# A change to a kernel

A Trainium2 kernel in raw Bass. Each change is traced through the code before it is run; then its result is given, and at the end why.

## The inputs

From the reference program:

~~~python
D_MODEL = 2048
BATCH = 1
SEQ = 128
DEPTH = 1
DEC_BATCH = 1
DEC_SEQ = 512
PAST_LEN = 256
GRID_W = 64
N_HEADS = 16
Q_LORA = 512
KV_LORA = 256
D_NOPE = 128
D_ROPE = 64
D_V = 128
ROPE_FREQS = D_ROPE // 4
ROPE_BASE = 10000.0
Q_BLOCK = 128
GM_WIDTH = 2048
GM_GROUPS = 8
GM_GC = GM_WIDTH // GM_GROUPS
CHUNK = 128
N_EXPERTS = 16
D_FF_EXPERT = D_MODEL // 2
EC_FACTOR = 2
IN_SPLITS = (Q_LORA, KV_LORA, D_ROPE, GM_WIDTH, GM_WIDTH, D_MODEL, D_MODEL)
IN_WIDTH = sum(IN_SPLITS)
EPS = 1e-6
kernel_name = "hybrid_mla_gmlp_ec_diffusion_step"
_drawn_inputs = setup_inputs
def setup_inputs(seed: int = 0) -> dict:
    key = jax.random.key(seed)
    ks = jax.random.split(key, 32)
    f = jnp.float32
    nrm = lambda k, shape, s: jax.random.normal(k, shape, f) * s
    L, D, H = DEPTH, D_MODEL, N_HEADS
    return {
        'x_prompt': nrm(ks[0], (BATCH, SEQ, D), 1.0),
        'x_sample': nrm(ks[1], (DEC_BATCH, DEC_SEQ, D), 1.0),
        'c': nrm(ks[2], (DEC_BATCH, D), 1.0),
        'cache_ckv': nrm(ks[3], (DEC_BATCH, L, PAST_LEN, KV_LORA), 1.0),
        'cache_krope': nrm(ks[4], (DEC_BATCH, L, PAST_LEN, D_ROPE), 1.0),
        'c_ctx': nrm(ks[5], (D,), 1.0),
        'g_attn': 1.0 + nrm(ks[6], (L, D), 0.02),
        'g_ffn': 1.0 + nrm(ks[7], (L, D), 0.02),
        'w_ada': nrm(ks[8], (L, D, 6 * D), 0.5 * D ** -0.5),
        'b_ada': nrm(ks[9], (L, 6 * D), 0.02),
        'w_in': nrm(ks[10], (L, D, IN_WIDTH), D ** -0.5),
        'g_qa': 1.0 + nrm(ks[11], (L, Q_LORA), 0.02),
        'w_qb': nrm(ks[12], (L, Q_LORA, H * (D_NOPE + D_ROPE)), Q_LORA ** -0.5),
        'g_kv': 1.0 + nrm(ks[13], (L, KV_LORA), 0.02),
        'w_uk': nrm(ks[14], (L, KV_LORA, H, D_NOPE), KV_LORA ** -0.5),
        'w_uv': nrm(ks[15], (L, KV_LORA, H, D_V), KV_LORA ** -0.5),
        'w_o_mla': nrm(ks[16], (L, H * D_V, D), (H * D_V) ** -0.5),
        'g_sgu': 1.0 + nrm(ks[17], (L, GM_WIDTH), 0.02),
        'w_s': nrm(ks[18], (L, GM_GROUPS, CHUNK, CHUNK), CHUNK ** -0.5),
        'b_s': 1.0 + nrm(ks[19], (L, GM_GROUPS, CHUNK), 0.02),
        'w_o_gm': nrm(ks[20], (L, GM_WIDTH, D), GM_WIDTH ** -0.5),
        'w_out': nrm(ks[21], (L, D, D), D ** -0.5),
        'w_router': nrm(ks[22], (L, D, N_EXPERTS), D ** -0.5),
        'w_e1': nrm(ks[23], (L, N_EXPERTS, D, D_FF_EXPERT), D ** -0.5),
        'w_e3': nrm(ks[24], (L, N_EXPERTS, D, D_FF_EXPERT), D ** -0.5),
        'w_e2': nrm(ks[25], (L, N_EXPERTS, D_FF_EXPERT, D), D_FF_EXPERT ** -0.5),
        'g_final': 1.0 + nrm(ks[26], (D,), 0.02),
    }
def setup_inputs(seed=0):
    import zlib
    import numpy as np
    out = dict(_drawn_inputs(seed))
    spreads = {}
    factors = {'cache_ckv': 8.0,
     'cache_krope': 8.0,
     'g_attn': 2.893,
     'g_ffn': 8.0,
     'g_qa': 8.0,
     'w_qb': 2.703,
     'g_kv': 2.708,
     'w_uk': 3.105,
     'g_sgu': 8.0,
     'b_s': 8.0,
     'g_final': 2.896}
    for name, (base, spread) in spreads.items():
        noise = np.random.default_rng([zlib.crc32(name.encode()), seed]).standard_normal(out[name].shape)
        drawn = base * np.exp(spread * noise) if base else spread * noise
        out[name] = __import__('jax').numpy.asarray(drawn.astype(out[name].dtype))
    for name, factor in factors.items():
        out[name] = (out[name] * factor).astype(out[name].dtype)
    return out
~~~

## The kernel

This version passes the check below. Parts that the changes do not touch are left out, as marked.

~~~python
from contextlib import ExitStack
import numpy as np
import concourse.bass as bass
from concourse import mybir
ALU = mybir.AluOpType
ACT = mybir.ActivationFunctionType
AX = mybir.AxisListType
F32 = mybir.dt.float32
F32R = mybir.dt.float32r
U32 = mybir.dt.uint32
P = 128
D = 2048
KT = D // P
N_CTX, N_LAT = 128, 512
N_TOK = N_CTX + N_LAT
TT = N_TOK // P
# ... lines 17 to 27 left out
NC = 512
KG = 4
PIECE = KG * NC
# ... lines 31 to 38 left out
class Stream:
    def __init__(self, sem, name, n_stage, n_w):
        self.landed = [sem(f"{name}_landed{s}") for s in range(n_stage)]
        self.hi, self.split, self.used = sem(f"{name}_hi"), sem(f"{name}_split"), sem(f"{name}_used")
        self.n_stage, self.n_w = n_stage, n_w
class Map:
    def __init__(self, nc, at):
        self.nc, self.at = nc, at
    def new(self, name, shape, dtype):
        size = 4 * int(np.prod(shape[1:]))
        t = self.nc.alloc_sbuf_tensor_at(name, list(shape), dtype, offset=self.at)
        self.at += (size + 31) // 32 * 32
        assert self.at <= SBUF_TO, (name, self.at)
        return t
# ... lines 53 to 58 left out
    def sem(name):
        made.append(nc.alloc_semaphore(name))
        return made[-1]
    return sem
def load_piece(sp, st, n, slot, dst, src):
    sp.wait_ge(st.split, n + 1)
    sp.dma_start(dst, src).then_inc(st.landed[slot], 16)
def piece_hi(act, st, n, slot, uses, dst, src):
    act.wait_ge(st.landed[slot], 16 * uses)
    act.wait_ge(st.used, n + 1)
    act.activation(dst, src, ACT.Copy).then_inc(st.hi, 1)
def piece_lo(dve, st, n, dst, src, hi):
    dve.wait_ge(st.hi, n + 1)
    dve.tensor_tensor(dst, src, hi.bitcast(F32), ALU.subtract).then_inc(st.split, 1)
def product(pe, out, x_hi, x_lo, w_hi, w_lo, first, last):
    pe.matmul(out, x_hi, w_hi, start=first, stop=False)
    pe.matmul(out, x_hi, w_lo, start=False, stop=False)
    return pe.matmul(out, x_lo, w_hi, start=False, stop=last)
def pool_wait(pool, sem, value, passed):
    pool.wait_ge(sem, value)
    pool.sem_inc(passed, 1)
def x_tile(I, t):
    return I["x_prompt"][0] if t == 0 else I["x_sample"][0, bass.ts(t - 1, P), :]
def dense_piece(pe, st, n, g, wslot, W, x_hi, x_lo, acc, acc_ready, acc_free, evacuated, width=NC):
    pe.wait_ge(st.split, n + 1 + st.n_stage)
    for t in range(TT):
        if g == 0 and evacuated is not None:
            pe.wait_ge(acc_free, evacuated + t + 1)
        for j in range(KG):
            k = KG * g + j
            ins = product(pe, acc[t][:, 0:width], x_hi[:, k, bass.ts(t, P)], x_lo[:, k, bass.ts(t, P)],
                          W.hi[:, wslot, bass.ts(j, width)], W.lo[:, wslot, bass.ts(j, width)], k == 0, k == KT - 1)
        if g == KG - 1 and t < TT - 1:
            ins.then_inc(acc_ready, 1)
    ins.then_inc(st.used, 1)
def wait_acc(engine, st, acc_ready, c, t):
    if t < TT - 1:
        engine.wait_ge(acc_ready, (TT - 1) * c + t + 1)
    else:
        engine.wait_ge(st.used, st.n_w + KG * c + KG)
A1 = 8
def phase_front(nc, M, I, W):
    m = Map(nc, M.phase_at)
    hT_at = m.at
    M.hT_hi = m.new("hT_hi", [P, KT, N_TOK], F32R)
    M.hT_lo = m.new("hT_lo", [P, KT, N_TOK], F32R)
    M.hT_end = m.at
# ... lines 106 to 112 left out
    M.qa = m.new("q_a", [P, TT, Q_LORA], F32)
    M.kvr = m.new("kv_and_rope", [P, TT, KVR], F32)
# ... lines 115 to 131 left out
    N_CH = 2 + 4 * D // NC
# ... lines 133 to 135 left out
    with ExitStack() as ctx:
        sem = phase_semaphores(ctx, nc)
        ps = [ctx.enter_context(nc.psum_tensor(f"i_ps{b}", [P, NC], F32)) for b in range(8)]
        ident0, ident_ok, pack_in, c_sil, c_zero, c_ok, one0, one_ok = (
            sem(n) for n in ("ident0", "ident_ok", "pack_in", "c_sil", "c_zero", "c_ok", "one0", "one_ok"))
        x_in = [sem(f"x_in{b}") for b in range(3)]
# ... lines 142 to 147 left out
        acc_ready, acc_free = sem("in_acc_ready"), sem("in_acc_free")
# ... lines 149 to 160 left out
        def _(sp):
            def load_x(t):
                if t >= 3:
                    sp.wait_ge(x_tr, 4 * (t - 2))
                sp.dma_start(x_row[t % 3][:], x_tile(I, t)).then_inc(x_in[t % 3], 16)
# ... lines 166 to 169 left out
            def load_in(n):
# ... lines 171 to 173 left out
                src = I["w_in_q"][g] if c == 0 else I["w_in_kv"][g] if c == 1 else I["w_in"][c - 2, g]
# ... lines 175 to 202 left out
        def _(pool):
# ... lines 204 to 211 left out
            def mod_store(b):
                pool.wait_ge(b_row, b + 1)
                for j in range(4):
                    c0 = 2 * D + b * D + j * NC
# ... lines 216 to 230 left out
        def _(act):
# ... lines 232 to 238 left out
            def turned(t):
# ... lines 240 to 257 left out
            def evacuate(c):
                func = ACT.Copy if c < 2 else ACT.Gelu_apprx_tanh if c < 2 + 2 * D // NC else ACT.Sigmoid
                for t in range(TT):
# ... lines 261 to 263 left out
                    dst = M.qa[:, t, :] if c == 0 else M.kvr[:, t, :] if c == 1 else ev[:, t, :]
# ... lines 265 to 286 left out
        def _(dve):
# ... lines 288 to 294 left out
            def turned(t):
# ... lines 296 to 299 left out
            def columns(g):
                dve.wait_ge(a_tr, g + 1)
                turn = ps[7][:, 0:2 * P].rearrange("p (h s j r) -> p h s j r", h=2, s=2, j=2)[:, :, :, :, 0:2]
# ... lines 303 to 363 left out
        def _(pe):
            def turn(t):
                pe.wait_ge(x_hat, t + 1)
                for q in range(4):
                    if t:
                        pe.wait_ge(*((ev_act, 2 * (t - 1) + q + 1) if q < 2 else (ev_dve, 2 * (t - 1) + q - 1)))
                    for j in range(4):
                        ins = pe.transpose(ps[q][:, bass.ts(j, P)], x_row[t % 3][:, bass.ts(4 * q + j, P)], M.ident[:])
                    ins.then_inc(x_tr, 1)
            def ada(g, q):
# ... lines 374 to 377 left out
                for i in range(2):
                    k = 2 * q + i
                    for j in range(4):
                        c0 = i * 4 * 2 * P + j * 2 * P
# ... lines 382 to 391 left out
            def dense(c, g, t):
                n, w = KG * c + g, WIDTH[c]
                if t == 0:
                    pe.wait_ge(d_split, n + 1)
                    if c == 0:
                        pe.wait_ge(h_lo, KG * g + KG)
                if g == 0 and c:
                    pe.wait_ge(acc_free, TT * (c - 1) + t + 1)
                for j in range(KG):
                    k = KG * g + j
                    ins = product(pe, ps[t][:, 0:w], M.hT_hi[:, k, bass.ts(t, P)], M.hT_lo[:, k, bass.ts(t, P)],
                                  W.hi[:, n % 2, bass.ts(j, w)], W.lo[:, n % 2, bass.ts(j, w)], k == 0, k == KT - 1)
                if t == TT - 1:
                    ins.then_inc(d_used, 1)
                elif g == KG - 1:
                    ins.then_inc(acc_ready, 1)
# ... lines 408 to 454 left out
def phase_mix(nc, M, I, W, O):
    m = Map(nc, M.phase_at)
    M.qaT_hi, M.qaT_lo = (m.new(f"qaT_{h}", [P, KG, N_TOK], F32R) for h in ("hi", "lo"))
    M.ckvT = m.new("ckvT", [P, 2, N_KEY], F32)
    M.ckvT_hi, M.ckvT_lo = (m.new(f"ckvT_{h}", [P, 2, N_KEY], F32R) for h in ("hi", "lo"))
    M.krT_hi, M.krT_lo = (m.new(f"krT_{h}", [2 * D_ROPE, N_KEY], F32R) for h in ("hi", "lo"))
    M.heads_at = m.at
# ... lines 462 to 482 left out
    turned = [m.new(f"gm_turned{b}", [P, KT, P], F32) for b in range(2)]
    assert m.at <= M.phase_at
    with ExitStack() as ctx:
        sem = phase_semaphores(ctx, nc)
        ps = [ctx.enter_context(nc.psum_tensor(f"x_ps{b}", [P, NC], F32)) for b in range(8)]
# ... lines 488 to 500 left out
        def _(sp):
# ... lines 502 to 513 left out
        def _(pool):
# ... lines 515 to 528 left out
        def _(act):
# ... lines 530 to 571 left out
        def _(dve):
# ... lines 573 to 628 left out
        def _(pe):
# ... lines 630 to 675 left out
def phase_heads(nc, M, I, W):
# ... lines 677 to 694 left out
    with ExitStack() as ctx:
        sem = phase_semaphores(ctx, nc)
        pair = [ctx.enter_context(nc.psum_tensor(f"h_ps{b}", [P, 2, NC], F32)) for b in range(4)]
        raw_in = [sem("hw_in0"), sem("hw_in1")]
        w_hi, w_lo = sem("hw_hi_done"), sem("hw_lo_done")
# ... lines 700 to 706 left out
        def tile(a, u):
            return LT * a + u + 1
# ... lines 709 to 719 left out
        def _(sp):
# ... lines 721 to 737 left out
        def _(act):
            def weights(n):
                b = n % 2
                act.wait_ge(raw_in[b], 16 * (n // 2 + 1))
                if n >= 2:
                    act.wait_ge(pk, n - 1)
                act.activation(part_hi[:, b, :], raw[:, b, 0:HW_Q + HW_K], ACT.Copy).then_inc(w_hi, 1)
# ... lines 745 to 750 left out
            def evac_kn(n):
                act.wait_ge(pk, n + 1)
                act.activation(kn[n % 2][0][:].rearrange("p (c n) -> p c n", c=2), pair[0][:, :, 0:N_KEY // 2], ACT.Copy).then_inc(e_hi, 1)
            def evac_v(n):
                act.wait_ge(pv, n + 1)
                act.activation(v[n % 2][0][:, 0:4, :], pair[1][:, 0, :].rearrange("p (t d) -> p t d", t=4), ACT.Copy)
                act.activation(v[n % 2][0][:, 4:KEYT, :], pair[1][:, 1, 0:(KEYT - 4) * P].rearrange("p (t d) -> p t d", d=P), ACT.Copy).then_inc(e_hi, 1)
# ... lines 758 to 763 left out
            def turn_hi(a, u):
# ... lines 765 to 769 left out
                act.activation(pT[0][:, :, bass.ts(u, P)].rearrange("p (c k) q -> p c k q", c=2),
                               lat_scores(u).rearrange("p c (k q) -> p c k q", q=P), ACT.Copy).then_inc(pt_hi, 1)
            def evac_o(a):
# ... lines 773 to 776 left out
                act.activation(o_sb[a % 2][:, N_CTX:], pair[1][:, 0, :], ACT.Copy).then_inc(o_ev, 1)
# ... lines 778 to 809 left out
        def _(dve):
            lo = lambda out, src, hi: dve.tensor_tensor(out, src, hi.bitcast(F32), ALU.subtract)
            def weights(n):
                b = n % 2
                dve.wait_ge(w_hi, n + 1)
                lo(part_lo[:, b, :], raw[:, b, 0:HW_Q + HW_K], part_hi[:, b, :]).then_inc(w_lo, 1)
# ... lines 816 to 819 left out
            def rotate(n):
# ... lines 821 to 823 left out
                for c, (x, y) in enumerate(((0, D_ROPE), (D_ROPE, P))):
                    dve.tensor_tensor(rot[c][:].rearrange("p (c n) -> p c n", c=2), pair[1][x:y, :, 0:N_TOK // 2],
                                      table[x:y, :].rearrange("p (c n) -> p c n", c=2), ALU.mult).then_inc(rot_part, 1)
                dve.wait_ge(rot_part, 2 * n + 2)
                dve.tensor_tensor(rot[0][:], rot[0][:], rot[1][:], ALU.add).then_inc(rot_sum, 1)
            def evac_qr(n):
                dve.wait_ge(e_hi, 4 * n + 2)
                lo(qr[n % 2][D_ROPE:P, :], rot[0][:], qr[n % 2][0:D_ROPE, :]).then_inc(e_lo, 1)
# ... lines 832 to 840 left out
            def top(a, u):
# ... lines 842 to 848 left out
                dve.tensor_scalar(red[:, 1, both], red[:, 0, both], -SM_SCALE, None, ALU.mult).then_inc(neg_ok, 1)
            def divide(a, u):
# ... lines 851 to 856 left out
                dve.tensor_scalar(prob[u % 2][:], prob[u % 2][:], red[:, 3, cols(u)], None, ALU.mult).then_inc(p_ok, 1)
            def turn_lo(a, u):
# ... lines 859 to 862 left out
                lo(part(1), lat_scores(u).rearrange("p c (k q) -> p c k q", q=P), part(0)).then_inc(pt_lo, 1)
# ... lines 864 to 900 left out
        def _(pe):
            def proj_q(n, which):
# ... lines 903 to 911 left out
                c0 = P * which
# ... lines 913 to 959 left out
            def turn(a, u):
                pe.wait_ge(p_ok, tile(a, u))
                if u == 0:
                    pe.transpose(ctx_scores(), prob_c[:], M.ident[:])
                for k in range(LAT_KEYS // P):
                    ins = pe.transpose(pair[2 + u % 2][:, k // 3, bass.ts(k % 3, P)], prob[u % 2][:, bass.ts(k, P)], M.ident[:])
                ins.then_inc(t_done, 1)
            def mix(a):
# ... lines 968 to 970 left out
                product(pe, pair[1][:, 1, 0:N_CTX], v[b][0][:, 0, :], v[b][1][:, 0, :], pTc[0][:], pTc[1][:], True, True)
                for k in range(LAT_KEYS // P):
                    ins = product(pe, pair[1][:, 0, :], v[b][0][:, k + 1, :], v[b][1][:, k + 1, :], pT[0][:, k, :], pT[1][:, k, :],
                                  k == 0, k == LAT_KEYS // P - 1)
                ins.then_inc(o_done, 1)
            proj_q(0, 0)
            proj_q(0, 1)
            proj_k(0)
            proj_v(0)
            for a in range(HEADS):
                ahead = a + 1 < HEADS
                scores(a, 0)
                if a:
                    turn(a - 1, 3)
                if ahead:
                    proj_q(a + 1, 0)
                if a:
                    mix(a - 1)
                scores(a, 1)
                turn(a, 0)
                if ahead:
                    proj_q(a + 1, 1)
                scores(a, 2)
                turn(a, 1)
                if ahead:
                    proj_k(a + 1)
                scores(a, 3)
                turn(a, 2)
                if ahead:
# ... lines 1000 to 1144 stand in the diff
    M.rows = m.new("rows", [SLOTS, EXPERTS], U32)
    M.route_at = m.at
    xr = [m.new(f"r_x{b}", [P, D], F32) for b in range(2)]
    gain = m.new("r_gain", [P, 2, D], F32)
    shift = m.new("r_shift", [P, 2, D], F32)
    g_row = m.new("r_g", [P, D], F32)
    square = m.new("r_square", [P, D], F32)
    hT = [m.new(f"r_hT{b}", [P, KT, P], F32) for b in range(2)]
    w_r = m.new("w_router_sb", [P, KT, EXPERTS], F32)
    st = m.new("r_stats", [P, 4, TT], F32)
    sm = m.new("r_softmax", [P, 4, TT], F32)
    logits = m.new("r_logits", [P, TT, EXPERTS], F32)
    aff = m.new("r_aff", [P, TT, EXPERTS], F32)
    affT = m.new("r_affT", [EXPERTS, N_TOK], F32)
    val = m.new("r_val", [EXPERTS, SLOTS], F32)
    idx = m.new("r_idx", [EXPERTS, SLOTS], U32)
    idx_f = m.new("r_idx_f", [EXPERTS, SLOTS], F32)
    with ExitStack() as ctx:
        sem = phase_semaphores(ctx, nc)
        ps = [ctx.enter_context(nc.psum_tensor(f"r_ps{b}", [P, NC], F32)) for b in range(8)]
        x_in, h_out = [sem("r_x_in0"), sem("r_x_in1")], [sem("r_h_out0"), sem("r_h_out1")]
        rows_in, w_in, zero, zeroed = sem("r_rows_in"), sem("r_w_in"), sem("r_zero"), M.pool_sem("r_zeroed")
        sq, var, std, inv, gain1, gain_ok, scaled, h_ok, h_tr, h_ev, logit, logit_ok, top, neg, ex, ex_inv, aff_ok, aff_tr, aff_ev = (
            sem(f"r_{n}") for n in ("sq", "var", "std", "inv", "gain1", "gain_ok", "scaled", "h_ok", "h_tr", "h_ev", "logit", "logit_ok", "top", "neg",
                                    "ex", "ex_inv", "aff_ok", "aff_tr", "aff_ev"))
        picked, picks, pick_tr, pick_ok = sem("r_picked"), sem("r_picks"), sem("r_pick_tr"), sem("r_pick_ok")
        block = ctx.enter_context(nc.Block())
        @block.sync
        def _(sp):
            sp.dma_start(xr[0][:], M.xn[bass.ts(0, P), :]).then_inc(x_in[0], 16)
            for r in range(2):
                sp.dma_start(gain[:, r, :], M.mod[r:r + 1, 4 * D:5 * D].to_broadcast((P, D))).then_inc(rows_in, 16)
            sp.dma_start(g_row[:], I["g_ffn"].to_broadcast((P, D))).then_inc(rows_in, 16)
            for r in range(2):
                sp.dma_start(shift[:, r, :], M.mod[r:r + 1, 3 * D:4 * D].to_broadcast((P, D))).then_inc(rows_in, 16)
            sp.dma_start(w_r[:], I["w_router"][0].rearrange("(k p) n -> p k n", p=P)).then_inc(w_in, 16)
            for t in range(TT):
                if t + 1 < TT:
# ... lines 1183 to 1185 left out
                    sp.dma_start(xr[(t + 1) % 2][:], M.xn[bass.ts(t + 1, P), :]).then_inc(x_in[(t + 1) % 2], 16)
# ... lines 1187 to 1191 left out
        def _(pool):
# ... lines 1193 to 1198 left out
        def _(act):
            def norm(t):
                act.wait_ge(x_in[t % 2], 16 * (t // 2 + 1))
# ... lines 1202 to 1208 left out
            for t in range(TT):
                if t + 1 < TT:
                    norm(t + 1)
                for q in range(4):
# ... lines 1213 to 1215 left out
                    act.activation(hT[t % 2][:, 4 * q:4 * q + 4, :], ps[q][:].rearrange("p (j n) -> p j n", j=4), ACT.Copy).then_inc(h_ev, 1)
# ... lines 1217 to 1222 left out
        def _(dve):
            def norm(t):
                dve.wait_ge(sq, t + 1)
                dve.tensor_scalar(st[:, 1, t:t + 1], st[:, 0, t:t + 1], 1.0 / D, EPS, ALU.mult, ALU.add).then_inc(var, 1)
# ... lines 1227 to 1229 left out
                if t == 0:
                    dve.wait_ge(rows_in, 80)
                    for r in range(2):
                        dve.scalar_tensor_tensor(gain[:, r, :], gain[:, r, :], 1.0, g_row[:], ALU.add, ALU.mult).then_inc(gain_ok, 1)
                dve.wait_ge(gain_ok, 2)
                dve.scalar_tensor_tensor(xr[t % 2][:], xr[t % 2][:], st[:, 3, t:t + 1], gain[:, min(t, 1), :], ALU.mult, ALU.mult).then_inc(scaled, 1)
                dve.wait_ge(scaled, t + 1)
                dve.tensor_tensor(xr[t % 2][:], xr[t % 2][:], shift[:, min(t, 1), :], ALU.add).then_inc(h_ok, 1)
# ... lines 1238 to 1244 left out
            dve.tensor_scalar(sm[:, 1, :], sm[:, 0, :], -1.0, None, ALU.mult).then_inc(neg, 1)
            for t in range(TT):
# ... lines 1247 to 1249 left out
                dve.tensor_scalar(aff[:, t, :], aff[:, t, :], sm[:, 3, t:t + 1], None, ALU.mult).then_inc(aff_ok, 1)
# ... lines 1251 to 1267 left out
            dve.tensor_scalar(idx_f[:, 0:CAP_LAT], idx_f[:, 0:CAP_LAT], float(N_CTX), None, ALU.add).then_inc(picks, 1)
# ... lines 1269 to 1273 left out
        def _(pe):
            pe.wait_ge(w_in, 16)
# ... lines 1276 to 1291 left out
            for t in range(TT):
                pe.wait_ge(aff_ok, t + 1)
                out = ps[6][0:EXPERTS, 0:P] if t == 0 else ps[5][0:EXPERTS, bass.ts(t - 1, P)]
                pe.transpose(out, aff[:, t, :], M.ident[:]).then_inc(aff_tr, 1)
            pe.wait_ge(picks, 1)
            pe.transpose(ps[7][0:SLOTS, 0:EXPERTS], val[:], M.ident[0:EXPERTS, 0:EXPERTS])
            pe.transpose(ps[7][0:SLOTS, EXPERTS:2 * EXPERTS], idx_f[:], M.ident[0:EXPERTS, 0:EXPERTS]).then_inc(pick_tr, 1)
def phase_experts(nc, M, I, W):
# ... lines 1300 to 1314 left out
    stage = lambda slot: W.stage[:, slot, :] if slot < 4 else more_stage[:, slot - 4, :]
    TXG = ((0, 6), (6, 12), (12, 16))
    with ExitStack() as ctx:
        sem = phase_semaphores(ctx, nc)
        pair = [ctx.enter_context(nc.psum_tensor(f"e_ps{b}", [P, 2, NC], F32)) for b in range(4)]
        s = Stream(sem, "ew", NS, NW)
        gathered, scattered = M.pool_sem("gathered"), M.pool_sem("scattered")
        idx_g, idx_s, passed, y_free = sem("idx_g"), sem("idx_s"), sem("e_passed"), sem("y_free")
        x_tr, x_hi, x_lo, sil_ok, hid_ok, h_tr, h_hi, h_lo, y_ev = (
            sem(f"e_{n}") for n in ("x_tr", "x_hi", "x_lo", "sil_ok", "hid_ok", "h_tr", "h_hi", "h_lo", "y_ev"))
# ... lines 1325 to 1328 left out
        def _(sp):
            def load(n, slot, src):
                load_piece(sp, s, n, slot, stage(slot), src)
# ... lines 1332 to 1345 left out
        def _(pool):
            pool.sem_inc(y_free, 1)
            pool.sem_inc(x_tr, 3)
            def gather(e):
                pool_wait(pool, x_tr, 3 * e + 3, passed)
                pool.tensor_copy(cur_g[:], M.rows[:, bass.ds(e, 1)]).then_inc(idx_g, 1)
                pool_wait(pool, idx_g, e + 1, passed)
                pool.indirect_dma_start(out=xg[:], out_offset=None, in_=M.h2,
                                        in_offset=bass.IndirectOffsetOnAxis(ap=cur_g[:, 0:1], axis=0)).then_inc(gathered, 16)
            def scatter(e):
                pool.tensor_copy(cur_s[:], M.rows[:, bass.ds(e, 1)]).then_inc(idx_s, 1)
                pool.tensor_copy(cur_gate[:], M.gates[:, bass.ds(e, 1)]).then_inc(idx_s, 1)
                pool_wait(pool, idx_s, 2 * e + 2, passed)
                pool_wait(pool, y_ev, 2 * e + 3, passed)
                pool.indirect_dma_start(out=M.moe, out_offset=bass.IndirectOffsetOnAxis(ap=cur_s[:, 0:1], axis=0),
                                        in_=y[:], in_offset=None, compute_op=ALU.add).then_inc(scattered, 16)
                pool_wait(pool, scattered, 16 * e + 16, y_free)
# ... lines 1363 to 1373 left out
        def _(act):
            def hi(n, j, i):
# ... lines 1376 to 1379 left out
            def rows_hi(e, g):
                act.wait_ge(x_tr, 3 * e + g + 4)
                dst, src = turned_rows(e, g, True)
                act.activation(dst, src, ACT.Copy).then_inc(x_hi, 1)
            def silu(e):
                act.wait_ge(s.used, NW + PB if isinstance(e, int) and e == 0 else NW + N0 + NP * (e - 1) + PB)
                act.activation(sil[:].rearrange("p (c n) -> p c n", c=2), pair[0][0:SLOTS, :, :], ACT.Silu).then_inc(sil_ok, 1)
            def hidden_hi(e):
                act.wait_ge(h_tr, e + 1)
                act.activation(hT_hi[:].rearrange("p (c k) n -> p c k n", c=2), pair[3][:, :, 0:HK // 2 * SLOTS].rearrange("p c (k n) -> p c k n", n=SLOTS),
                               ACT.Copy).then_inc(h_hi, 1)
# ... lines 1391 to 1437 left out
        def _(dve):
            dve.sem_inc(s.split, NS)
            sub = lambda out, src, part: dve.tensor_tensor(out, src, part.bitcast(F32), ALU.subtract)
            def lo(n, j, i):
# ... lines 1442 to 1444 left out
            def rows_lo(e, g):
                dve.wait_ge(x_hi, 3 * e + g + 1)
                dst, src = turned_rows(e, g, False)
                sub(dst, src, turned_rows(e, g, True)[0]).then_inc(x_lo, 1)
            def hidden(e):
                dve.wait_ge(s.used, NW + N0 if isinstance(e, int) and e == 0 else NW + N0 + NP * (e - 1) + 2 * PB)
                dve.wait_ge(sil_ok, e + 1)
                dve.tensor_tensor(hid[:].rearrange("p (c n) -> p c n", c=2), pair[1][0:SLOTS, :, :],
                                  sil[:].rearrange("p (c n) -> p c n", c=2), ALU.mult).then_inc(hid_ok, 1)
# ... lines 1454 to 1488 left out
        def _(pe):
            pe.sem_inc(s.used, NW)
            pe.sem_inc(y_ev, 1)
            def turn_rows(e, g):
# ... lines 1493 to 1496 left out
                if g == 2:
                    pe.wait_ge(x_lo, 3 * e + 1)
# ... lines 1499 to 1502 left out
            def up(n, q, w, out):
                pe.wait_ge(s.split, n + 1 + NS)
# ... lines 1505 to 1509 left out
                ins.then_inc(s.used, 1)
# ... lines 1511 to 1516 left out
            def down(e, n, c, q, w):
                if q == 0 and c == 0:
                    pe.wait_ge(h_lo, e + 1)
                pe.wait_ge(s.split, n + 1 + NS)
# ... lines 1521 to 1525 left out
                ins.then_inc(s.used, 1)
            def body(i, rows=True):
                n0 = NP * i + N0
                pe.wait_ge(x_lo, 3 * i + 6)
# ... lines 1530 to 1546 left out
            pe.wait_ge(x_lo, 3)
# ... lines 1548 to 1561 left out
def phase_final(nc, M, I, W, O):
# ... lines 1563 to 1565 left out
    gate = m.new("f_gate2", [P, 2, D], F32)
# ... lines 1567 to 1569 left out
    with ExitStack() as ctx:
        sem = phase_semaphores(ctx, nc)
        x_in, y_out = [sem("f_x_in0"), sem("f_x_in1")], [sem("f_y_out0"), sem("f_y_out1")]
# ... lines 1573 to 1576 left out
        def _(sp):
            def load(t):
                if t >= 2:
                    sp.wait_ge(y_out[t % 2], 16 * (t // 2))
                sp.dma_start(xr[t % 2][:], M.xn[bass.ts(t, P), :]).then_inc(x_in[t % 2], 16)
                sp.dma_start(moe[t % 2][:], M.moe[bass.ts(t, P), :]).then_inc(x_in[t % 2], 16)
            for r in range(2):
                sp.dma_start(gate[:, r, :], M.mod[r:r + 1, 5 * D:6 * D].to_broadcast((P, D))).then_inc(rows_in, 16)
            load(0)
            sp.dma_start(g_row[:], I["g_final"].rearrange("(a n) -> a n", a=1).to_broadcast((P, D))).then_inc(g_in, 16)
            for t in range(TT):
# ... lines 1588 to 1590 left out
                dst = O["y_prompt"][0] if t == 0 else O["y_sample"][0, bass.ts(t - 1, P), :]
                sp.dma_start(dst, xr[t % 2][:]).then_inc(y_out[t % 2], 16)
# ... lines 1593 to 1595 left out
        def _(act):
# ... lines 1597 to 1604 left out
        def _(dve):
            def add(t):
                dve.wait_ge(x_in[t % 2], 32 * (t // 2 + 1))
                dve.tensor_tensor(moe[t % 2][:], moe[t % 2][:], gate[:, min(t, 1), :], ALU.mult).then_inc(gated, 1)
                dve.wait_ge(gated, t + 1)
                dve.tensor_tensor(xr[t % 2][:], xr[t % 2][:], moe[t % 2][:], ALU.add).then_inc(summed, 1)
# ... lines 1611 to 1613 left out
            for t in range(TT):
# ... lines 1615 to 1617 left out
                dve.tensor_scalar(st[:, 1, t:t + 1], st[:, 0, t:t + 1], 1.0 / D, EPS, ALU.mult, ALU.add).then_inc(var, 1)
# ... lines 1619 to 1621 left out
                dve.scalar_tensor_tensor(xr[t % 2][:], xr[t % 2][:], st[:, 3, t:t + 1], g_row[:], ALU.mult, ALU.mult).then_inc(y_ok, 1)
# ... lines 1623 to 1627 left out
def constants():
    a = rope_angles()
    cos = np.ones((N_TOK, 2, 2, ROPE_FREQS), np.float32)
    sin = np.zeros((N_TOK, 2, 2, ROPE_FREQS), np.float32)
    cos[N_CTX:] = np.cos(a)[:, :, None, :]
    sin[N_CTX:] = np.stack([-np.sin(a), np.sin(a)], 2)
    rows = np.concatenate([cos.reshape(N_TOK, D_ROPE), sin.reshape(N_TOK, D_ROPE)], 1)
    return {"rope_rows": rows, "rope_cols": np.ascontiguousarray(rows.T)}
def build(nc, I, O, phases=99):
    outer = ExitStack()
    M, W = Names(), Names()
    M.pool_sem = lambda name: outer.enter_context(nc.semaphore(name))
    keep = Map(nc, SBUF_FROM)
    M.ident = keep.new("ident", [P, P], F32)
    M.c_st = keep.new("c_st", [P, KT, 32], F32)
    W.at = keep.at
    W.stage = keep.new("w_stage", [P, 4, PIECE], F32)
    W.hi_at = keep.at
    W.hi = keep.new("w_hi", [P, 3, PIECE], F32R)
    W.lo_at = keep.at
    W.lo = keep.new("w_lo", [P, 3, PIECE], F32R)
    M.phase_at = keep.at
    dram = lambda name, shape: nc.dram_tensor(name, shape, F32, kind="Internal").ap()
    M.mod = dram("mod", [2, 6 * D])
    M.acts = dram("acts", [N_TOK, 4 * D])
    M.oaT = dram("oaT", [D, N_TOK])
    M.ma = dram("ma", [N_TOK, D])
    M.mT = dram("mT", [D, N_TOK])
    M.xn = dram("xn", [N_TOK, D])
    M.h2 = dram("h2", [N_TOK, D])
    M.moe = dram("moe", [N_TOK, D])
# ... lines 1659 to 1665 stand in the diff
    outer.close()
def pieces(w, width):
    return w.reshape(KG, KG, P, -1, width).transpose(3, 0, 2, 1, 4).reshape(-1, KG, P, KG * width)
def laid_out(name, a):
    if name in ("w_o_mla", "w_o_gm", "w_out"):
        return pieces(a[0], NC)
    if name in ("w_e1", "w_e3"):
        return a.reshape(EXPERTS, 8, 2, P, D_FF).transpose(0, 1, 3, 2, 4).reshape(EXPERTS, 8, P, PIECE)
    if name == "w_e2":
        return a.reshape(EXPERTS, 4, 2, P, 2, D // 2).transpose(0, 4, 1, 3, 2, 5).reshape(EXPERTS, 2, 4, P, PIECE)
    return a
def front_inputs(c, c_ctx, g_attn, w_ada, b_ada):
    w = w_ada[0].reshape(P, KT, 6 * D)
    first = w[:, :, 0:2 * D].reshape(P, A1, 2, 2, KG, 2, 2, P)
    first = first.transpose(4, 1, 0, 2, 3, 5, 6, 7).reshape(KG, A1, P, PIECE)
    rest = w[:, :, 2 * D:].reshape(P, KT, 4, D).transpose(2, 1, 0, 3)
    by_tile = lambda v: np.repeat(v.reshape(KG, 2, 2, P).transpose(3, 0, 2, 1)[..., None], 2, -1).reshape(P, 2 * KT)
    b, g = b_ada[0], g_attn[0]
    cs = np.stack([c_ctx, c[0]]).reshape(2, P, KT).transpose(1, 0, 2).reshape(P, 2 * KT)
    cols = np.concatenate([cs, by_tile(b[0:D]), by_tile(b[D:2 * D]), by_tile(g)], 1)
    b2 = np.zeros((4, 4, 32, NC), np.float32)
    b2[:, :, 0:2, :] = b[2 * D:].reshape(4, 4, 1, NC)
    return {"w_ada1": first, "w_ada2": rest, "front_cols": cols, "b_ada2": b2.reshape(4, P, NC)}
def head_weights(w_qb, w_uk, w_uv):
    q = w_qb[0].reshape(KG, P, HEADS, D_Q)
# ... lines 1691 to 1696 left out
def kernel(**inputs):
# ... lines 1698 to 1700 left out
    arrays, I, O = {}, {}, {}
    front = {n: np.asarray(inputs[n]) for n in ("c", "c_ctx", "g_attn", "w_ada", "b_ada")}
    own = {n: np.asarray(inputs[n]) for n in ("w_qb", "w_uk", "w_uv")}
    rest = {n: a for n, a in inputs.items() if n not in own and n not in front and n != "w_in"}
    w_in = np.asarray(inputs["w_in"])[0]
    rest["w_in_q"] = pieces(w_in[:, 0:Q_LORA], Q_LORA)[0]
    rest["w_in_kv"] = pieces(w_in[:, Q_LORA:Q_LORA + KVR], KVR)[0]
    rest["w_in"] = pieces(w_in[:, Q_LORA + KVR:], NC)
    for name, a in {**rest, **constants(), **front_inputs(**front), "w_heads": head_weights(**own)}.items():
        a = np.ascontiguousarray(laid_out(name, np.asarray(a)))
        arrays[f"in_{name}"] = a
        I[name] = nc.dram_tensor(f"in_{name}", a.shape, mybir.dt.from_np(a.dtype), kind="ExternalInput").ap()
    for name, shape in _OUTS.items():
        O[name] = nc.dram_tensor(f"out_{name}", shape, F32, kind="ExternalOutput").ap()
# ... lines 1715 to 1717 left out
~~~

## The check

Each version is built for the chip and then run in the instruction-level simulator with its race detector on. The run must end, and the outputs must be finite and agree with the reference within bounds. A version can fail by a data race, a semaphore race, a deadlock, NaN or inf, wrong values, a read of memory that it has not written, or a refusal by the build. The simulator fills memory that was never written with NaN and refuses most reads of bytes that still belong to an earlier tile. The race detector takes semaphore waits and drains, with what follows from them, as order. Queue order serves between TensorE's matmuls and transposes, except in the row-tile case below; on another engine it does not order a compute instruction's write after an earlier compute instruction's read, whatever the distance. It also counts as data races, when nothing orders them, two engines on one PSUM bank and 32-partition quadrant, reads included; two matmuls from different row tiles of one tiling mode into one bank and quadrant; and two Pool instructions in which different Q7 cores both read or both write the same 16 partitions, the cores being counted from each operand's start partition. A wait on an engine's compute instruction covers its earlier compute instructions. Most reads of SBUF or PSUM bytes last written under another tensor's name are refused, padding included.

## Change 1, to the kernel above

~~~diff
--- before.py
+++ after.py
@@ -1000,145 +1000,243 @@
                     proj_v(a + 1)
             turn(HEADS - 1, 3)
             mix(HEADS - 1)
-def phase_project(nc, M, I, W, kind):
+def phase_projects(nc, M, I, W):
     m = Map(nc, M.phase_at)
-    x_hi, x_lo = (m.new(f"{kind}_xT_{h}", [P, KT, N_TOK], F32R) for h in ("hi", "lo"))
-    x_raw = m.new(f"{kind}_xT_raw", [P, 2, KG, N_TOK], F32)
-    side = m.new(f"{kind}_side", [P, TT, NC], F32)
-    more = m.new(f"{kind}_more", [P, TT, NC], F32)
-    if kind == "gm":
-        turned = m.new("gm_back", [P, 2, KG, P], F32)
-    if kind == "out":
-        gate = m.new("gate1", [P, 2, NC], F32)
+    x_hi, x_lo = (m.new(f"xT_{h}", [P, KT, N_TOK], F32R) for h in ("hi", "lo"))
+    x_raw = m.new("xT_raw", [P, 2, KG, N_TOK], F32)
+    side = m.new("side", [P, TT, NC], F32)
+    more = m.new("more", [P, TT, NC], F32)
+    turned = Map(nc, W.hi_at + 8 * PIECE).new("m_turned", [P, 2, KG, P], F32)
+    gate = Map(nc, W.lo_at + 8 * PIECE).new("gate1", [P, 2, 2, NC], F32)
     N_CH = D // NC
-    source = {"mla": M.oaT, "gm": M.obT, "out": M.mT}[kind]
-    weight = {"mla": "w_o_mla", "gm": "w_o_gm", "out": "w_out"}[kind]
-    XT = source.rearrange("(g j p) n -> g p j n", g=KG, j=KG)
-    WT = I[weight]
-    N_SIDE = {"mla": TT, "gm": 2 * TT, "out": TT + 2}[kind]
+    GM, MLA, OUT = range(3)
+    XT = {GM: M.obT, MLA: M.oaT, OUT: M.mT}
+    WT = {GM: I["w_o_gm"], MLA: I["w_o_mla"], OUT: I["w_out"]}
+    PER = KG * N_CH
+    N_PIECES = 3 * PER
     with ExitStack() as ctx:
         new = phase_semaphores(ctx, nc)
-        sem = lambda n: new(f"proj_{kind}_{n}")
-        ps = [ctx.enter_context(nc.psum_tensor(f"{kind}_ps{b}", [P, NC], F32)) for b in range(8)]
-        d = Stream(sem, "w", 4, 2)
+        sem = lambda n: new(f"proj_{n}")
+        ps = [ctx.enter_context(nc.psum_tensor(f"p_ps{b}", [P, NC], F32)) for b in range(8)]
+        w_in, w_h, w_split, w_used = [sem(f"w_in{b}") for b in range(4)], sem("w_hi"), sem("w_split"), sem("w_used")
         x_in, x_h, x_l = [sem("x_in0"), sem("x_in1")], sem("x_hi"), sem("x_lo")
-        acc_ready, acc_free, passed = sem("acc_ready"), sem("acc_free"), sem("passed")
-        side_in, stored = M.pool_sem(f"{kind}_side_in"), M.pool_sem(f"{kind}_stored")
-        prod, res, tr, tr_ev, back_free = sem("prod"), sem("res"), sem("tr"), sem("tr_ev"), sem("back_free")
+        acc_ready, acc_free = sem("acc_ready"), sem("acc_free")
+        side_in = [M.pool_sem(f"proj_side_in{t}") for t in range(TT)]
+        gate_in, stored = [M.pool_sem(f"proj_gate_in{b}") for b in range(2)], [M.pool_sem(f"proj_stored{t}") for t in range(TT)]
+        turn_out = [M.pool_sem(f"proj_turn_out{b}") for b in range(2)]
+        res, tr, tr_ev = sem("res"), sem("tr"), sem("tr_ev")
         block = ctx.enter_context(nc.Block())
-        stage = lambda g: W.stage[:, g, :]
+        stage = lambda n: W.stage[:, n % 4, :]
+        def chunk(s, i):
+            return N_CH * s + i
+        def wait_acc(engine, s, i, t):
+            if t < TT - 1:
+                engine.wait_ge(acc_ready, (TT - 1) * chunk(s, i) + t + 1)
+            else:
+                engine.wait_ge(w_used, KG * (chunk(s, i) + 1))
+        def wait_free_group(engine, s, g):
+            if s:
+                engine.wait_ge(w_used, PER * s - KG + g + 1)
+        def x_at(s, g):
+            return KG * s + g
         @block.sync
         def _(sp):
-            def weights(n, i, g):
-                load_piece(sp, d, n, g, stage(g), WT[i, g])
+            def load_w(n):
+                if n >= 4:
+                    sp.wait_ge(w_split, n - 3)
+                sp.dma_start(stage(n), WT[n // PER][(n % PER) // KG, n % KG]).then_inc(w_in[n % 4], 16)
+            def load_x(s, g):
+                if x_at(s, g) >= 2:
+                    sp.wait_ge(x_l, x_at(s, g) - 1)
+                if s == OUT:
+                    for b in range(2):
+                        sp.wait_ge(turn_out[b], 16 * ((TT * (g + 1) + 1 - b) // 2))
+                src = XT[s].rearrange("(g j p) n -> g p j n", g=KG, j=KG)[g]
+                sp.dma_start(x_raw[:, g % 2], src).then_inc(x_in[g % 2], 16)
             for g in range(KG):
-                if g >= 2:
-                    sp.wait_ge(x_l, g - 1)
-                sp.dma_start(x_raw[:, g % 2], XT[g]).then_inc(x_in[g % 2], 16)
-                weights(g, 0, g)
-            with sp.Fori(1, N_CH) as i:
-                for g in range(KG):
-                    weights(KG * i + g, i, g)
+                load_x(GM, g)
+                load_w(g)
+            for n in range(KG, N_PIECES):
+                load_w(n)
+                s, r = n // PER, n % PER
+                if s < OUT and r == KG:
+                    load_x(s + 1, 0)
+                    load_x(s + 1, 1)
+                if s > GM and r == 2:
+                    load_x(s, 2)
+                if s == MLA and r == 3:
+                    load_x(s, 3)
         @block.gpsimd
         def _(pool):
-            pool.sem_inc(back_free, 2)
-            pool.sem_inc(tr_ev, 2)
-            tile = lambda ap, t, i, c0=0: ap[bass.ts(t, P), bass.ds(i * NC + c0, NC)]
-            with pool.Fori(0, N_CH) as i:
+            tile = lambda ap, t, i, c0=0: ap[bass.ts(t, P), c0 + i * NC:c0 + (i + 1) * NC]
+            def load(s, i, t):
+                if s == OUT:
+                    pool.dma_start(side[:, t, :], x_tile(I, t)[:, bass.ts(i, NC)]).then_inc(side_in[t], 16)
+                else:
+                    pool.dma_start(side[:, t, :], tile(M.acts, t, i, 3 * D if s == GM else 2 * D)).then_inc(side_in[t], 16)
+                    if s == MLA:
+                        pool.dma_start(more[:, t, :], tile(M.ma, t, i)).then_inc(side_in[t], 16)
+            def load_gate(i):
+                for r in range(2):
+                    pool.dma_start(gate[:, i % 2, r, :], M.mod[r:r + 1, 2 * D + i * NC:2 * D + (i + 1) * NC].to_broadcast((P, NC))).then_inc(gate_in[i % 2], 16)
+            for t in range(TT):
+                load(GM, 0, t)
+            for c in range(3 * N_CH):
+                s, i = c // N_CH, c % N_CH
                 for t in range(TT):
-                    if kind == "out":
-                        src = (I["x_prompt"][0] if t == 0 else I["x_sample"][0, bass.ts(t - 1, P), :])[:, bass.ds(i * NC, NC)]
-                    else:
-                        src = tile(M.acts, t, i, 2 * D if kind == "mla" else 3 * D)
-                    pool.dma_start(side[:, t, :], src).then_inc(side_in, 16)
-                    if kind == "gm":
-                        pool.dma_start(more[:, t, :], tile(M.ma, t, i)).then_inc(side_in, 16)
-                if kind == "out":
-                    for r in range(2):
-                        pool.dma_start(gate[:, r, :], M.mod[r:r + 1, bass.ds(i * NC + 2 * D, NC)].to_broadcast((P, NC))).then_inc(side_in, 16)
+                    pool.wait_ge(res, TT * c + t + 1)
+                    if s == MLA and i < N_CH - 1:
+                        n = TT * i + t
+                        pool.wait_ge(tr_ev, n + 1)
+                        pool.dma_start(M.mT.rearrange("(j p) n -> p j n", p=P)[:, i * KG:(i + 1) * KG, bass.ts(t, P)],
+                                       turned[:, n % 2]).then_inc(turn_out[n % 2], 16)
+                    elif s != MLA:
+                        dst = M.ma if s == GM else M.xn
+                        pool.dma_start(tile(dst, t, i), side[:, t, :]).then_inc(stored[t], 16)
+                if s == MLA and i >= 2:
+                    load_gate(i - 2)
+                if s == OUT and i < 2:
+                    load_gate(i + 2)
                 for t in range(TT):
-                    if kind == "gm":
-                        pool_wait(pool, tr_ev, TT * i + t + 3, passed)
-                        pool.dma_start(M.mT.rearrange("(j p) n -> p j n", p=P)[:, bass.ds(i * KG, KG), bass.ts(t, P)],
-                                       turned[:, t % 2]).then_inc(stored, 16)
-                        pool_wait(pool, stored, 16 * TT * i + 16 * t + 16, back_free)
-                    else:
-                        pool_wait(pool, res, TT * i + t + 1, passed)
-                        pool.dma_start(tile(M.ma if kind == "mla" else M.xn, t, i), side[:, t, :]).then_inc(stored, 16)
-                pool_wait(pool, stored, 16 * TT * i + 16 * TT, passed)
+                    if c + 1 < 3 * N_CH:
+                        if s == MLA and i == 0:
+                            pool.wait_ge(stored[t], 16 * N_CH)
+                        if s != MLA:
+                            pool.wait_ge(stored[t], 16 * (c + 1 if s == GM else c + 1 - N_CH))
+                        load((c + 1) // N_CH, (c + 1) % N_CH, t)
+            for t in range(TT):
+                pool.wait_ge(stored[t], 16 * 2 * N_CH)
         @block.scalar
         def _(act):
-            def weights(n, i, g):
-                piece_hi(act, d, n, g, i + 1, W.hi[:, g % 2, :], stage(g))
+            def weights(n):
+                act.wait_ge(w_in[n % 4], 16 * (n // 4 + 1))
+                if n >= 2:
+                    act.wait_ge(w_used, n - 1)
+                act.activation(W.hi[:, n % 2, :], stage(n), ACT.Copy).then_inc(w_h, 1)
+            def x_part(s, g):
+                act.wait_ge(x_in[g % 2], 16 * (x_at(s, g) // 2 + 1))
+                wait_free_group(act, s, g)
+                act.activation(x_hi[:, KG * g:KG * g + KG, :], x_raw[:, g % 2], ACT.Copy).then_inc(x_h, 1)
             def back(i):
                 for t in range(TT):
-                    act.wait_ge(tr, TT * i + t + 1)
-                    act.wait_ge(back_free, TT * i + t + 1)
-                    act.activation(turned[:, t % 2], ps[5 + t % 2][:].rearrange("p (j n) -> p j n", j=KG), ACT.Copy).then_inc(tr_ev, 1)
+                    n = TT * i + t
+                    act.wait_ge(tr, n + 1)
+                    if n >= 2:
+                        act.wait_ge(turn_out[n % 2], 16 * (n // 2))
+                    act.activation(turned[:, n % 2], ps[5 + n % 2][:].rearrange("p (j n) -> p j n", j=KG), ACT.Copy).then_inc(tr_ev, 1)
+            def last_hi():
+                wait_free_group(act, OUT, KG - 1)
+                for t in range(TT):
+                    n = TT * (N_CH - 1) + t
+                    act.wait_ge(tr, n + 1)
+                    act.activation(x_hi[:, KT - KG:KT, bass.ts(t, P)], ps[5 + n % 2][:].rearrange("p (j n) -> p j n", j=KG), ACT.Copy).then_inc(x_h, 1)
             for g in range(KG):
-                act.wait_ge(x_in[g % 2], 16 * (g // 2 + 1))
-                act.activation(x_hi[:, KG * g:KG * g + KG, :], x_raw[:, g % 2], ACT.Copy).then_inc(x_h, 1)
-                weights(g, 0, g)
-            with act.Fori(1, N_CH) as i:
-                for g in range(KG):
-                    weights(KG * i + g, i, g)
-                    if g == 1 and kind == "gm":
-                        back(i - 1)
-            if kind == "gm":
-                back(N_CH - 1)
+                x_part(GM, g)
+                weights(g)
+            for n in range(KG, N_PIECES):
+                weights(n)
+                s, r = n // PER, n % PER
+                if s < OUT and r == PER - 2:
+                    x_part(s + 1, 0)
+                if s < OUT and r == PER - 1:
+                    x_part(s + 1, 1)
+                if s > GM and r == 0:
+                    x_part(s, 2)
+                if s == MLA and r == 1:
+                    x_part(s, 3)
+                if s == MLA and r > KG and r % KG == 1:
+                    back(r // KG - 1)
+                if s == OUT and r == 1:
+                    last_hi()
         @block.vector
         def _(dve):
-            dve.sem_inc(d.split, d.n_stage)
-            def weights(n, g):
-                piece_lo(dve, d, n, W.lo[:, g % 2, :], stage(g), W.hi[:, g % 2, :])
-            def combine(i):
-                dve.wait_ge(side_in, 16 * N_SIDE * i + 16 * N_SIDE)
+            sub = lambda out, src, hi: dve.tensor_tensor(out, src, hi.bitcast(F32), ALU.subtract)
+            def weights(n):
+                dve.wait_ge(w_h, n + 1)
+                sub(W.lo[:, n % 2, :], stage(n), W.hi[:, n % 2, :]).then_inc(w_split, 1)
+            def x_part(s, g):
+                dve.wait_ge(x_h, x_at(s, g) + 1)
+                sub(x_lo[:, KG * g:KG * g + KG, :], x_raw[:, g % 2], x_hi[:, KG * g:KG * g + KG, :]).then_inc(x_l, 1)
+            def last_lo():
                 for t in range(TT):
-                    wait_acc(dve, d, acc_ready, i, t)
-                    if kind == "out":
-                        dve.tensor_tensor(more[:, t, :], ps[t][:], gate[:, min(t, 1), :], ALU.mult).then_inc(acc_free, 1)
-                        dve.wait_ge(acc_free, TT * i + t + 1)
+                    dve.wait_ge(x_h, 3 * KG - 1 + t + 1)
+                    sub(x_lo[:, KT - KG:KT, bass.ts(t, P)], ps[5 + (TT * (N_CH - 1) + t) % 2][:].rearrange("p (j n) -> p j n", j=KG),
+                        x_hi[:, KT - KG:KT, bass.ts(t, P)]).then_inc(x_l, 1)
+            def combine(s, i):
+                c = chunk(s, i)
+                if s == OUT:
+                    dve.wait_ge(gate_in[i % 2], 32 * (i // 2 + 1))
+                for t in range(TT):
+                    wait_acc(dve, s, i, t)
+                    dve.wait_ge(side_in[t], 16 * (c + 1 if s == GM else 2 * c + 2 - N_CH if s == MLA else c + 1 + N_CH))
+                    if s == OUT:
+                        dve.tensor_tensor(more[:, t, :], ps[t][:], gate[:, i % 2, min(t, 1), :], ALU.mult).then_inc(acc_free, 1)
+                        dve.wait_ge(acc_free, TT * c + t + 1)
                         dve.tensor_tensor(side[:, t, :], side[:, t, :], more[:, t, :], ALU.add).then_inc(res, 1)
-                    elif kind == "mla":
+                    elif s == MLA:
                         dve.tensor_tensor(side[:, t, :], ps[t][:], side[:, t, :], ALU.mult).then_inc(acc_free, 1)
-                        dve.wait_ge(acc_free, TT * i + t + 1)
-                        dve.sem_inc(res, 1)
+                        dve.wait_ge(acc_free, TT * c + t + 1)
+                        dve.tensor_tensor(more[:, t, :], side[:, t, :], more[:, t, :], ALU.add).then_inc(res, 1)
                     else:
                         dve.tensor_tensor(side[:, t, :], ps[t][:], side[:, t, :], ALU.mult).then_inc(acc_free, 1)
-                        dve.wait_ge(acc_free, TT * i + t + 1)
-                        dve.tensor_tensor(more[:, t, :], side[:, t, :], more[:, t, :], ALU.add).then_inc(res, 1)
+                        dve.wait_ge(acc_free, TT * c + t + 1)
+                        dve.sem_inc(res, 1)
             for g in range(KG):
-                dve.wait_ge(x_h, g + 1)
-                dve.tensor_tensor(x_lo[:, KG * g:KG * g + KG, :], x_raw[:, g % 2], x_hi[:, KG * g:KG * g + KG, :].bitcast(F32),
-                                  ALU.subtract).then_inc(x_l, 1)
-                weights(g, g)
-            with dve.Fori(1, N_CH) as i:
-                for g in range(KG):
-                    weights(KG * i + g, g)
-                    if g == 0:
-                        combine(i - 1)
-            combine(N_CH - 1)
+                x_part(GM, g)
+                weights(g)
+            for n in range(KG, N_PIECES):
+                weights(n)
+                s, r = n // PER, n % PER
+                if s < OUT and r == PER - 2:
+                    x_part(s + 1, 0)
+                if s < OUT and r == PER - 1:
+                    x_part(s + 1, 1)
+                if r % KG == 0:
+                    combine((n - 1) // PER, ((n - 1) % PER) // KG)
+                if s > GM and r == 0:
+                    x_part(s, 2)
+                if s == MLA and r == 1:
+                    x_part(s, 3)
+                if s == OUT and r == 1:
+                    last_lo()
+            combine(OUT, N_CH - 1)
         @block.tensor
         def _(pe):
-            pe.sem_inc(d.used, d.n_w)
+            def dense(n):
+                s, i, g = n // PER, (n % PER) // KG, n % KG
+                c = chunk(s, i)
+                pe.wait_ge(w_split, n + 1)
+                if i == 0:
+                    pe.wait_ge(x_l, x_at(s, g) + 1 if (s, g) != (OUT, KG - 1) else 3 * KG - 1 + TT)
+                for t in range(TT):
+                    if g == 0 and c:
+                        pe.wait_ge(acc_free, TT * (c - 1) + t + 1)
+                    for j in range(KG):
+                        k = KG * g + j
+                        ins = product(pe, ps[t][:], x_hi[:, k, bass.ts(t, P)], x_lo[:, k, bass.ts(t, P)],
+                                      W.hi[:, n % 2, bass.ts(j, NC)], W.lo[:, n % 2, bass.ts(j, NC)], k == 0, k == KT - 1)
+                    if g == KG - 1 and t < TT - 1:
+                        ins.then_inc(acc_ready, 1)
+                ins.then_inc(w_used, 1)
             def turn(i):
                 for t in range(TT):
-                    pe.wait_ge(res, TT * i + t + 1)
-                    pe.wait_ge(tr_ev, TT * i + t + 1)
+                    n = TT * i + t
+                    pe.wait_ge(res, TT * chunk(MLA, i) + t + 1)
+                    if i == N_CH - 1:
+                        if t >= 2:
+                            pe.wait_ge(x_l, 3 * KG - 1 + t - 1)
+                        else:
+                            pe.wait_ge(tr_ev, n - 1)
+                    elif n >= 2:
+                        pe.wait_ge(tr_ev, n - 1)
                     for j in range(KG):
-                        ins = pe.transpose(ps[5 + t % 2][:, bass.ts(j, P)], more[:, t, bass.ts(j, P)], M.ident[:])
+                        ins = pe.transpose(ps[5 + n % 2][:, bass.ts(j, P)], more[:, t, bass.ts(j, P)], M.ident[:])
                     ins.then_inc(tr, 1)
-            def chunk(i, evacuated):
-                for g in range(KG):
-                    pe.wait_ge(x_l, g + 1)
-                    dense_piece(pe, d, KG * i + g, g, g % 2, W, x_hi, x_lo, ps, acc_ready, acc_free, evacuated)
-                    if g == 0 and kind == "gm" and evacuated is not None:
-                        turn(i - 1)
-            chunk(0, None)
-            with pe.Fori(1, N_CH) as i:
-                chunk(i, TT * (i - 1))
-            if kind == "gm":
-                turn(N_CH - 1)
+            for n in range(N_PIECES):
+                dense(n)
+                c, g = n // KG, n % KG
+                if g == 0 and chunk(MLA, 0) < c <= chunk(OUT, 0):
+                    turn(c - 1 - chunk(MLA, 0))
 def phase_route(nc, M, I, W):
     m = Map(nc, M.phase_at)
     M.gates = m.new("gates", [SLOTS, EXPERTS], F32)
@@ -1659,7 +1757,7 @@
     M.obT = dram("obT", [D, N_TOK])
     todo = [lambda: phase_front(nc, M, I, W), lambda: phase_mix(nc, M, I, W, O),
             lambda: phase_heads(nc, M, I, W),
-            *((lambda kind=kind: phase_project(nc, M, I, W, kind)) for kind in ("mla", "gm", "out")),
+            lambda: phase_projects(nc, M, I, W),
             lambda: phase_route(nc, M, I, W), lambda: phase_experts(nc, M, I, W), lambda: phase_final(nc, M, I, W, O)]
     for phase in todo[:phases]:
         phase()
~~~

### Trace

1. Hunks, in order.
 - `phase_project`, run three times, becomes one `phase_projects` with 3 stages (GM, MLA, OUT), 16 pieces each and 48 in all.
 - Buffers: x_hi, x_lo, x_raw, side and more are kept. `turned` moves into slot 2 of W.hi, `gate` into slot 2 of W.lo.
 - Semaphores: w_in[4], w_h, w_split, w_used, x_in[2], x_h, x_l, acc_ready, acc_free, side_in[5], gate_in[2], stored[5], turn_out[2], res, tr, tr_ev.
 - SP: `load_w` and `load_x`, the latter with `turn_out` waits for OUT.
 - Pool: loads, stores and `mT` stores on a static loop over 12 chunks.
 - ACT, DVE, PE: unrolled loops, plus `back`, `last_hi`, `last_lo` and `turn`.
 - `build`: one phase entry replaces three.

2. Space and names. PIECE is 4*512 = 2048 floats, or 8192 bytes. `W.hi_at + 8 * PIECE` is 16384 bytes on, the start of slot 2. `turned` takes 2*4*128*4 = 4096 bytes and `gate` 2*2*512*4 = 8192, so both fit one slot. The phase writes W.hi and W.lo only at `n % 2`, so slot 2 is free of them. ACT writes `turned` before the pool DMA reads it, and the gate DMA precedes DVE's read. The phase map holds 2*40960 + 20480 + 2*10240 = 122880 bytes, 4096 less than the old gm form. No fault here.

3. Weight ring. `sp.wait_ge(w_split, n - 3)` covers the split of piece n-4, which follows ACT's read through w_h. Slot 1 gets loads 1, 5, 9, 13, 17, 21; ACT waits `16 * (n // 4 + 1)`. For n = 5 that is 32, which loads 1 and 5 meet. W.hi slot reuse waits `w_used >= n - 1`, i.e. piece n-2 multiplied, and DVE's W.lo write follows through w_h. The ring is ordered.

4. GM stage. Does side get overwritten too early? DVE multiplies into side after `side_in[t] >= 16*(c+1)`, waits acc_free, and increments res. Pool waits `TT * c + t + 1`, stores, then waits `stored[t] >= 16*(c+1)` before it reloads. At c = 3 it waits 64, so M.ma is complete for tile t before MLA reads it. Banks 0 to 4 are rewritten only after `acc_free >= TT*(c-1)+t+1`. Both are closed by those waits.

5. Change from GM to MLA. SP at n = 4 loads MLA groups 0 and 1 after x_l >= 3 and 4. ACT at n = 14 takes `x_part(1, 0)` with `w_used >= 13`, so piece 12, the last reader of group 0, is finished. At n = 16 ACT takes `x_part(1, 2)`, waiting x_in[0] >= 64. That load is issued by SP at n = 18, after `load_w(18)` has waited w_split >= 15, which does not need ACT past piece 15. `load_x(MLA, 2)` waits x_l >= 5, given by group 0. At n = 19 `load_x(MLA, 3)` waits x_l >= 6. The lookahead holds, and nothing stops here.

6. SP at n = 20: s = 1, r = 4. `load_w(20)` waits w_split >= 17, met. Then `if s < OUT and r == KG:` runs `load_x(2, 0)` and `load_x(2, 1)`. For the first, x_at = 8 and x_l >= 7 is reached by MLA group 2. Next come the waits on `turn_out[b]` at `16 * ((TT * (g + 1) + 1 - b) // 2)`: for g = 0, b = 0 gives 48 and b = 1 gives 32. Those are the stores of the five turned tiles of MLA chunk 0 (n = 0, 2, 4 and n = 1, 3). SP stands in program order, so `load_w(21)` is not issued until both are met.

7. Can these stores happen without piece 21? Pool issues each after `pool.wait_ge(tr_ev, n + 1)`. tr_ev is incremented only in ACT's `back`, called at `if s == MLA and r > KG and r % KG == 1`. The first such r is 5, piece 21, and in that trip `weights(n)` comes before `back(0)`. `weights(21)` waits w_in[1] >= 16 * (21 // 4 + 1) = 96. The loads issued into slot 1 so far are 1, 5, 9, 13 and 17, five in all, so w_in[1] is 80. The sixth is `load_w(21)`, behind SP's wait.

8. Is any initial credit or other increment able to break this? The old code had `pool.sem_inc(tr_ev, 2)`, which is gone, and nothing seeds turn_out. The only increments of turn_out are the `mT` stores. So the cycle closes: SP waits for turn_out, Pool waits for tr_ev, ACT waits for w_in[1], which waits for SP. PE joins: after `dense(20)`, `turn(0)` transposes tiles 0 and 1, then tile 2 needs tr_ev >= 1. No timing avoids it. Even past that, `load_x(2, 1)` at the same spot would ask for chunk 1's turns, i.e. pieces 20 to 23, of which SP has loaded only 20.

9. Remaining places, briefly. x_l reaches 11 after OUT group 2 and 16 after `last_lo`, which agrees with `3 * KG - 1 + TT`. MLA side_in at c = 4 is 2*4+2-4 = 6 increments of 16, four from GM and two from MLA, consistent. `turn` uses banks 5 and 6, apart from the accumulators, and tile 2 waits for tile 0's evacuation. DVE's `gate` read waits 32 per slot use. Nothing here is met before n = 20.

10. Weighing. The GM stage and the first MLA chunk appear ordered on the printed lines. The wait in step 6 is met on every schedule and cannot be satisfied, so the forecast is that SP, ACT, Pool and PE stall in the MLA stage and the run does not end.

Verdict before the run: it deadlocks (chance of passing: 2 in 100).

### Result

The version deadlocked.

~~~text
DeadlockException: Deadlock detected!
simulate(): machine quiescent with 17 timeline(s) still parked — deadlock:
  Core 0: PL waits for ACT, ACT waits for SP, SP waits for PL.
  The program has branches, so an instruction said to be still to come may never run.
  Core 0: PL is stuck at I-12161 (DMACopy, kernel.py:1091): proj_tr_ev (Sem131) is 0 and must be >= 1. ACT I-12419 (Activation, kernel.py:1126) would add 1, but comes 2 instructions after I-12416, where ACT is stuck; 14 more instructions would add to it.
  Core 0: ACT is stuck at I-12416 (EventSema
~~~

## Trying a fix

Steps 6 to 8 found it: `proj_tr_ev` is 0 and must be >= 1 at PL, with ACT and SP closing the circle. The text is cut in ACT's own line. Group 1 needs piece 25's `back(1)`, so both loads must follow `load_w(25)`, yet each precede its own `x_part`, at pieces 30 and 31.

~~~diff
--- before.py
+++ after.py
@@ -1060,5 +1060,5 @@
                 load_w(n)
                 s, r = n // PER, n % PER
-                if s < OUT and r == KG:
+                if s < OUT and r == 3 * KG:
                     load_x(s + 1, 0)
                     load_x(s + 1, 1)
~~~

At n = 28 SP has issued pieces 21 and 25, so `back(0)` and `back(1)` can fill both `turn_out` counts: 80 and 80 for group 1. ACT takes the groups at n = 30 and 31. The MLA groups now load at n = 12, before n = 14. Group 2 at n = 34 needs counts 128 and 112 from `back(2)` at piece 29. The remaining risk is a race or count in the OUT stage, which has not run yet; the printed counts agree. Chance of passing: 88 in 100.

The patched version passed the check.

The pass confirms that the OUT loads, moved past the pieces their stores need, end the cycle and that the OUT stage, which the failing run never reached, passes the check; the patched version was not run on a chip. It cures the fault. "both loads must follow `load_w(25)`" is false: group 0 needs only `load_w(21)`. It gives up earlier loads, as the MLA pair also moves from n = 4 to 12 without need; testing the stage apart would keep that pair early.

## Why change 1 failed

The deciding rule comes from the code: SP issues in program order, so a wait placed before a load must not depend on a piece loaded after it. Before the change each projection was its own phase: the kind "out" read `M.mT` only in a block that followed the one that stored it, so no weight load of the storing phase stood behind that read. The cycle depends on no timing, so a chip would hang too (not run); the Trainium skill's page on debugging hangs lists unsatisfiable semaphore waits as a cause.

The trace in hindsight. Steps 6 and 7 decided it, and step 8 closed the cycle. The side remark of step 8 also holds: `load_x(2, 1)` wants 80 on both `turn_out` semaphores, which takes chunk 1's tiles, and at n = 20 SP has loaded only piece 20 of pieces 20 to 23. `back(1)` needs piece 25 as well; the patched version issues both OUT loads at r = 12, after piece 28. Its pass supports in simulation what steps 2 to 5 and 9 closed, with the MLA pair of step 5 now loaded at n = 12.

To carry over. When separate passes are merged into one static issue order, check each prefetch that waits for an intermediate result: everything that result needs from the same queue must be issued before the wait.
